# A change to a kernel

A Trainium2 kernel in Tile. Each change is traced through the code before it is run; then its result is given, and at the end why.

## The inputs

From the reference program:

~~~python
D_MODEL = 1024
BATCH = 1
SEQ = 256
DEPTH = 2
N_META = 16
CHUNK = 128
PAD = CHUNK
ROPE_THETA = 10000.0
EPS = 1e-6
LB_FLOOR = 1e-30
RET_HEADS = 4
RET_DK = 128
RET_DV = 256
HG_HEADS = 8
HG_DK = 128
HG_DV = 128
DA_HEADS = 8
DA_DH = 64
DA_DV = 2 * DA_DH
N_BRANCH = 3
BRANCH_WIDTH = 1024
D_FF = 2816
CONV_W = 3
Q_BLOCK = 128
MASK_VALUE = -1e30
RET_QK_W = RET_HEADS * RET_DK
RET_V_W = RET_HEADS * RET_DV
HG_K_W = HG_HEADS * HG_DK
HG_V_W = HG_HEADS * HG_DV
DA_QK_W = DA_HEADS * 2 * DA_DH
DA_V_W = DA_HEADS * DA_DV
IN_SPLITS = (RET_QK_W, RET_QK_W, RET_V_W, RET_V_W, HG_K_W, HG_K_W, HG_V_W, HG_V_W, DA_QK_W, DA_QK_W, DA_V_W, N_BRANCH * D_MODEL)
IN_WIDTH = sum(IN_SPLITS)
F32 = jnp.float32
kernel_name = 'hybrid_retention_hgrn2_diffattn_block'
_drawn_inputs = setup_inputs
def setup_inputs(seed: int = 0) -> dict:
    key = jax.random.key(seed)
    ks = jax.random.split(key, 16)
    def nrm(k, shape, scale):
        return jax.random.normal(k, shape, F32) * scale
    return {
        'x': nrm(ks[0], (BATCH, SEQ, D_MODEL), 1.0),
        'meta': nrm(ks[1], (N_META, D_MODEL), 1.0),
        'norm_mix_g': 1.0 + nrm(ks[2], (DEPTH, D_MODEL), 0.02),
        'w_in': nrm(ks[3], (DEPTH, D_MODEL, IN_WIDTH), D_MODEL ** -0.5),
        'w_branch': nrm(ks[4], (DEPTH, N_BRANCH, BRANCH_WIDTH, D_MODEL), BRANCH_WIDTH ** -0.5),
        'w_out': nrm(ks[5], (DEPTH, D_MODEL, D_MODEL), D_MODEL ** -0.5),
        'hg_lb': nrm(ks[6], (DEPTH, HG_K_W), 0.1),
        'da_lambda': nrm(ks[7], (DEPTH, 4, DA_DH), 0.1),
        'da_subln_g': 1.0 + nrm(ks[8], (DEPTH, DA_DV), 0.02),
        'norm_ffn_g': 1.0 + nrm(ks[9], (DEPTH, D_MODEL), 0.02),
        'w_ffn_in': nrm(ks[10], (DEPTH, D_MODEL, 2 * D_FF), D_MODEL ** -0.5),
        'ffn_conv_w': nrm(ks[11], (DEPTH, CONV_W, 2 * D_FF), CONV_W ** -0.5),
        'ffn_conv_b': nrm(ks[12], (DEPTH, 2 * D_FF), 0.01),
        'w_ffn_out': nrm(ks[13], (DEPTH, D_FF, D_MODEL), D_FF ** -0.5),
        'norm_final_g': 1.0 + nrm(ks[14], (D_MODEL,), 0.02),
    }
def setup_inputs(seed=0):
    import zlib
    import numpy as np
    out = dict(_drawn_inputs(seed))
    spreads = {}
    factors = {'da_subln_g': 4.753,
     'norm_ffn_g': 2.723,
     'ffn_conv_b': 5.683,
     'norm_final_g': 8.311,
     'hg_lb': 8.0}
    for name, (base, spread) in spreads.items():
        noise = np.random.default_rng([zlib.crc32(name.encode()), seed]).standard_normal(out[name].shape)
        drawn = base * np.exp(spread * noise) if base else spread * noise
        out[name] = __import__('jax').numpy.asarray(drawn.astype(out[name].dtype))
    for name, factor in factors.items():
        out[name] = (out[name] * factor).astype(out[name].dtype)
    return out
~~~

## The kernel

This version passes the check below. Parts that the changes do not touch are left out, as marked.

~~~python
import bisect
import heapq
import math
from contextlib import ExitStack
import numpy as np
import concourse.bass as bass
import concourse.tile as tile
from concourse import mybir
from concourse.bass_isa import ReduceOp
F32 = mybir.dt.float32
F32R = mybir.dt.float32r
U8 = mybir.dt.uint8
U16 = mybir.dt.uint16
AF = mybir.ActivationFunctionType
ALU = mybir.AluOpType
PSUM = bass.MemoryType.PSUM
ADD, SUB, MUL = ALU.add, ALU.subtract, ALU.mult
P = 128
DEPTH = 2
META = 16
SEQ = 256
T = META + SEQ
D = 1024
KD = D // P
FF = 2816
FK = FF // P
EPS = 1e-6
THETA = 10000.0
RET_HEADS, RET_DK = 4, 128
DA_DH = 64
MASKED = -1e30
LEVELS = (64, 32, 16, 8, 4, 2, 1)
TAIL = T - 2 * P
BANK = 512
CHUNK_TILES = 8
SLOTS = 14
RAWS, ROUNDED = 7, 5
LEAD = 6.0
MARGIN = 12.0
EARLY = 12.0
DEFER = 4
WARM = 11
MARKS = "+!*"
LATE = 3
ASIDE, LATER = 8, 6.0
AROUND = FK - 2
HOLD, PULL = 3.0, 8.0
SAFE = 1.0
SURE = 0.3
URGENT = 3
BASE = {"rq": 0, "rk": 4, "rv": 8, "rg": 16, "hq": 24, "hf": 32, "hi": 40, "hg": 48,
        "dq": 56, "dk": 64, "dv": 72, "m0": 80, "m1": 88, "m2": 96}
def _pairs(name, lo, hi):
    return [(name, j) for j in range(lo, hi)]
ORDER = (
# ... lines 56 to 74 left out
def _ktiles(name):
    return FK if name == "fo" else KD
def _ks(name):
    ks = list(range(_ktiles(name)))
    if name in BASE or name == "fi":
        return ks
    blocks = [ks[i : i + 4][::-1] for i in range(0, len(ks), 4)]
    if name == "wo":
        blocks[-1] = [5, 4, 7, 6]
    return sum(blocks, [])
# ... lines 85 to 106 left out
STREAM = sum(2 * _ktiles(n) for n, _ in ORDER if n[0] not in MARKS)
T0 = META - 2
FULL = ("rk", "rv", "hf", "hi", "dk", "dv")
def _moving(x, t0=0):
    return x.rearrange("p (two t) -> p t two", two=2)[:, t0 // 2 :, :]
def _stored(x, t0=0):
    if len(x.shape) == 2:
        return x.rearrange("p (two t) -> p two t", two=2)[:, :, t0 // 2 :]
    return x.rearrange("p a (two t) -> p a two t", two=2)[:, :, :, t0 // 2 :]
def _in_order(x):
    if len(x.shape) == 2:
        return x.rearrange("p (t two) -> p two t", two=2)
    return x.rearrange("p a (t two) -> p a two t", two=2)
def _took(columns):
    return max(0.1117, columns / 2400 + 0.0025)
def _rope_perm(d):
    out = []
    for q in range(d // 32):
        out += list(range(16 * q, 16 * q + 16))
        out += list(range(d // 2 + 16 * q, d // 2 + 16 * q + 16))
    return np.array(out)
def _columns(name, tile_):
    c = np.arange(tile_ * P, (tile_ + 1) * P)
    if name in ("rq", "rk"):
        return c[_rope_perm(128)]
    if name in ("dq", "dk"):
        p = _rope_perm(64)
        return c[np.concatenate([p, 64 + p])]
    return c
# ... lines 136 to 158 left out
def _rope_tables(d, reps):
    f = np.float32
    inv = f(THETA) ** (-np.arange(0, d, 2, dtype=f) / f(d))
    ang = np.arange(T, dtype=f)[None, :] * inv[:, None].astype(f)
    cos, sin = np.cos(ang).astype(f), np.sin(ang).astype(f)
    perm = _rope_perm(d)
    c = np.concatenate([cos, cos])[perm]
    s = np.concatenate([-sin, sin])[perm]
    return np.tile(c, (reps, 1)), np.tile(s, (reps, 1))
C_COS_R, C_SIN_R, C_COS_D, C_SIN_D, C_MASK, C_IDENT, C_OWN, C_DECT, C_FIRST, C_SUM, C_MAP, C_END = \
    np.cumsum([0, T, T, T, T, T, P, P, P, 4 * META, 4 * META, 2]).tolist()
def _constants():
# ... lines 171 to 178 left out
    def decay(keys, queries):
        gap = (queries[None, :] - keys[:, None]).astype(f)
        d = np.exp(lg[None, :, None] * np.maximum(gap, 0)[:, None, :]) * f(RET_DK ** -0.5)
        return np.where(gap[:, None, :] >= 0, d, 0).astype(f)
# ... lines 183 to 188 left out
    hd, m, q = k[:, None] // (2 * META), k[:, None] // META % 2, k[:, None] % META
    to, key = k[None, : 4 * META] // META, k[None, : 4 * META] % META
# ... lines 191 to 193 left out
    def level(s, keys, queries):
        q, key = np.arange(queries)[None, :], np.arange(keys)[:, None]
        return ((key // (2 * s) == q // s) & (key % (2 * s) < s)).astype(f)
    def odd(keys, queries):
        return (np.arange(keys)[:, None] == 2 * np.arange(queries)[None, :] + 1).astype(f)
    def even(keys, queries):
        return (np.arange(keys)[:, None] == np.arange(queries)[None, :] // 2 * 2).astype(f)
    lev = np.zeros((P, 2 * 64 + 192), f)
    block = [level(s, 32, 16) for s in LEVELS[2:6]] + [odd(32, 16), even(32, 32)]
    lev[:, :112] = np.tile(np.concatenate(block, axis=1), (4, 1))
# ... lines 204 to 206 left out
S_GM, S_GF, S_LB, S_SUB, S_CW, S_CB, S_END = np.cumsum(
    [0, DEPTH * KD, DEPTH * KD, DEPTH * 8, DEPTH, DEPTH * 3 * 2 * FK, DEPTH * 2 * FK]).tolist()
L_LAM, L_END = 5 * 64, 5 * 64 + DEPTH * 4 * DA_DH
def _small(norm_mix_g, norm_ffn_g, hg_lb, da_subln_g, ffn_conv_w, ffn_conv_b):
    def feat(a):
        a = a.reshape(-1, a.shape[-1] // P, P)
        return a.transpose(2, 0, 1).reshape(P, -1)
    parts = [feat(norm_mix_g), feat(norm_ffn_g), feat(hg_lb), feat(da_subln_g),
             feat(ffn_conv_w), feat(ffn_conv_b)]
    return np.ascontiguousarray(np.concatenate(parts, axis=1))
# ... lines 217 to 231 left out
    def __init__(self, engine, run, cost, key, func):
        self.engine, self.run, self.cost, self.key, self.func = engine, run, cost, key, func
        self.tiles, self.need, self.after, self.then, self.ready, self.fed, self.due = set(), 0, [], [], 0.0, 0.0, math.inf
class _Plan:
    LAG = {"pe": 0.20, "act": 0.13, "dve": 0.12, "pool": 0.15, "sp": 2.0}
    SAME = {"pe": 0.0, "act": 0.13, "dve": 0.12, "pool": 0.1, "sp": 0.0}
    FREE = 0.05
    SHARE = 0.35
    RELOAD = 8.0
    SWITCH = 1.3
    SETS = {AF.Exp: "le", AF.Ln: "le", AF.Silu: "silu", AF.Sigmoid: "sigmoid"}
    def __init__(self, tc):
        self.tc, self.nc = tc, tc.nc
        self.ops, self.seen, self.tag, self.room, self.same = [], {}, {}, {}, {}
        self.key = 0.0
        self.group = None
        self.psum = set()
        self.main = []
    def tile(self, pool, shape, dtype, tag, bufs, name):
        t = pool.tile(shape, dtype, tag=tag, name=name, bufs=bufs)
        n = t.tensor.name
        self.seen[n] = []
        if tag in ("main", "bank", "acc"):
            self.psum.add(n)
        self.tag[n] = tag
        self.room[tag] = bufs
        return t
    def own(self, *aps):
        name = aps[0].tensor.name
        self.seen[name] = []
        for ap in aps:
            self.same[ap.tensor.name] = name
    def _span(self, ap):
        step = ap.ap[0][0]
        lo = ap.offset % step
        hi = lo + 1 + sum((n - 1) * abs(s) for s, n in ap.ap[1:])
        if ap.tensor.name in self.psum:
            lo, hi = lo // BANK * BANK, -(-hi // BANK) * BANK
        if ap.dtype == U16:
            lo, hi = lo / 2, hi / 2
        return self.same.get(ap.tensor.name, ap.tensor.name), lo, hi
# ... lines 273 to 299 left out
    def hold(self, *tiles):
        for t in tiles:
            self.ops[-1].tiles.add(t.tensor.name)
    def queue(self, first, last):
        first.need += 1
        last.then.append(first)
    def in_turn(self, ops):
        taken, last = {}, {}
        for op in ops:
            for n in sorted(op.tiles):
                tag = self.tag[n]
                if n in taken:
                    self.queue(op, taken[n])
                    continue
                taken[n] = op
                if last.get(tag, op) is not op:
                    self.queue(op, last[tag])
                last[tag] = op
    def spread(self, ops, a, b):
        total = sum(o.cost + 0.25 for o in ops)
        at = 0.0
        for o in ops:
            o.key = a + (b - a) * at / total
            at += o.cost + 0.25
    def order(self):
# ... lines 325 to 334 left out
        held, out = set(), []
        engines = {"pe": 0.0, "act": 0.0, "dve": 0.0, "pool": 0.0, "sp": 0.0}
        later = {e: [] for e in engines}
        now = {e: [] for e in engines}
# ... lines 339 to 342 left out
        def push(op):
            nonlocal count
            count += 1
            heapq.heappush(later[op.engine], (op.ready, count, op))
# ... lines 347 to 349 left out
        def start(op, t):
            want = {}
            for n in op.tiles:
                if n not in held:
                    want[self.tag[n]] = want.get(self.tag[n], 0) + 1
            op.room = 0.0
            for tag, k in want.items():
                if len(free[tag]) < k:
                    return None
                op.room = max(op.room, sorted(free[tag])[k - 1])
            return max(t, op.room)
        def rank(op, t):
            if op.engine == "pe" and op not in mains:
                if max(op.fed, op.room) + SAFE > t:
                    return math.inf
                return op.key - PULL if beside and op.fed + SURE <= t else op.key + HOLD
            if op.due - reached < URGENT:
                return op.due - 1000.0
            late = 8.0 if op.func in self.SETS and self.SETS[op.func] != tables else 0.0
            return op.key + late
# ... lines 370 to 372 left out
        while len(out) < todo:
# ... lines 374 to 412 left out
            if e == "pool" and op.func is not None:
                if op.func != code:
                    code, t = op.func, max(t, engines[e] + self.RELOAD)
                engines["dve"] += self.SHARE * max(0.0, min(engines["dve"], t + cost) - t)
                sums.append((t, t + cost))
            if e == "dve":
                cost += self.SHARE * sum(max(0.0, min(b, t + cost) - max(a, t)) for a, b in sums[-2:])
            engines[e] = t + cost
# ... lines 421 to 443 left out
    def issue(self):
        order = [None] + self.order()
        with self.tc.manual_schedule():
            for op in order:
                if op is None:
                    self.nc.scalar.preload_act_table_set("natural_log_exp_and_others")
                else:
                    op.run()
class _Engine:
    def __init__(self, plan, engine, name, fixed, each):
        self.plan, self.engine, self.name, self.fixed, self.each = plan, engine, name, fixed, each
    def __getattr__(self, method):
        f = getattr(self.engine, method)
        def call(*args, **kw):
# ... lines 458 to 485 left out
            elif method == "dma_start":
                cost = self.fixed + self.each * n * outs[0].shape[0] + (0.7 if kw.get("transpose") else 0.0)
            self.plan.add(self.name, lambda: f(*args, **kw), cost, outs, ins, kind)
        return call
class _Weights:
    def __init__(self, plan, w, act, dve, sp):
        self.plan, self.w = plan, w
        self.act, self.dve, self.sp = act, dve, sp
        self.used = 0
        nc, size = plan.nc, 4 * CHUNK_TILES * P
        nc.alloc_sbuf_tensor("weights", [P, (RAWS + ROUNDED) * CHUNK_TILES * P], F32)
        base = nc.sbuf_base - (RAWS + ROUNDED) * size
        def place(name, i, dt):
            t = nc.alloc_sbuf_tensor_at(name, [P, CHUNK_TILES * P], dt, offset=base + i * size)
            return t.ap()
# ... lines 501 to 507 left out
    def next(self):
        c, i = divmod(self.used, CHUNK_TILES)
        self.used += 1
        if i == 0:
# ... lines 512 to 515 left out
            for p in range(pieces):
# ... lines 517 to 519 left out
                self.act.activation(hi[:, cols], raw[:, cols], AF.Copy)
                self.dve.tensor_tensor(out=lo[:, cols], in0=raw[:, cols], in1=hi[:, cols].bitcast(F32), op=SUB)
                for op in self.plan.ops[-2:]:
                    op.due = due
# ... lines 524 to 526 left out
    def chunk(self):
        for _ in range(CHUNK_TILES):
            self.next()
        return self.cut
def build(tc, a, depth=DEPTH, probe=None):
    with ExitStack() as ctx:
        plan = _Plan(tc)
        _trace(ctx, tc, plan, a, depth, probe or {})
        plan.issue()
    return plan
def _trace(ctx, tc, plan, a, depth, probe):
    nc = tc.nc
    act = _Engine(plan, nc.scalar, "act", 0.105, 0.833e-3)
    dve = _Engine(plan, nc.vector, "dve", 0.065, 1.052e-3)
    pe = _Engine(plan, nc.tensor, "pe", 0.0, 4 / 2400)
    pool = _Engine(plan, nc.gpsimd, "pool", 0.04, 0.85e-3)
    sync = _Engine(plan, nc.sync, "sp", 0.06, 4 / 360e3)
    act_queue = _Engine(plan, nc.scalar, "act", 0.06, 0.0)
    weights = _Weights(plan, a["w"], act, dve, sync)
    cp = ctx.enter_context(tc.tile_pool(name="cp", bufs=1))
    sp = ctx.enter_context(tc.tile_pool(name="sp", bufs=SLOTS))
    gp = ctx.enter_context(tc.tile_pool(name="gp", bufs=3))
    tp = ctx.enter_context(tc.tile_pool(name="tp", bufs=2))
    mp = ctx.enter_context(tc.tile_pool(name="mp", bufs=2, space=PSUM))
    bp = ctx.enter_context(tc.tile_pool(name="bp", bufs=2, space=PSUM))
    serial = [0]
    def new(pool_, shape, dt, tag, bufs, name):
        serial[0] += 1
        return plan.tile(pool_, shape, dt, tag, bufs, f"{name}_{serial[0]}")
    def fixed(shape, name, dt=F32):
        return new(cp, shape, dt, name, 1, name)
    def slot(name, dt=F32):
        return new(sp, [P, 4 * T], dt, "slot", SLOTS, name)
    def slot4(name, dt=F32):
        return slot(name, dt).rearrange("p (a t) -> p a t", a=4)
    def gate_tile(name):
        return new(gp, [P, KD, T], F32, "gate", 3, name)
    def temp(cols, tag, bufs=2):
        return new(tp, [P, cols], F32, tag, bufs, tag)
    def temp2(tag, bufs=2):
        return temp(2 * T, tag, bufs).rearrange("p (a t) -> p a t", a=2)
    def bank(name):
        return new(bp, [P, 512], F32, "bank", 2, name)
    def acc_bank(name):
        return new(bp, [P, 512], F32, "acc", 2, name)
    def tt(out, x, y, op):
        dve.tensor_tensor(out=out, in0=x, in1=y, op=op)
    def stt(out, x, s, y, op0, op1):
        dve.scalar_tensor_tensor(out=out, in0=x, scalar=s, in1=y, op0=op0, op1=op1)
    def ts(out, x, s1, s2, op0, op1=ALU.bypass):
        dve.tensor_scalar(out=out, in0=x, scalar1=s1, scalar2=s2, op0=op0, op1=op1)
    def pair(t, n=2):
        return t.unsqueeze(1).to_broadcast([t.shape[0], n, t.shape[1]])
    def note(name, t):
        if name in probe:
            sync.dma_start(probe[name], t)
# ... lines 583 to 601 left out
    plan.key = 18.0 + EARLY
    dve.tensor_copy(masks, once[:, :L_LAM])
    plan.key = -5.0
    def ones(value, name):
        t = fixed([P, P], name)
        pool.memset(t, value)
        return t
# ... lines 609 to 619 left out
    def x_tile(k, folded):
        return tuple(t[:, k % 4, :] for t in xs[1 if k >= 4 else 2 if folded else 0])
# ... lines 622 to 624 left out
    def lambda_init(li):
        return 0.8 - 0.6 * math.exp(-0.3 * li)
    def parameters():
# ... lines 628 to 633 left out
        tt(sm, e[:, 0], e[:, 1], ADD)
        dve.reciprocal(sm, sm)
        tt(e, e, pair(sm), MUL)
        tt(lbp[:, 0], e[:, 0], e[:, 0], SUB)
# ... lines 638 to 644 left out
        tt(pr, lp[:, :, 0, :], lp[:, :, 1, :], MUL)
        dve.tensor_reduce(out=sl, in_=pr, axis=mybir.AxisListType.X, op=ADD)
        act.activation(sl, sl, AF.Exp)
        for li in range(DEPTH):
# ... lines 649 to 653 left out
    def rsqrt(out, ms, scale=1.0):
        act.activation(out, ms, AF.Ln, bias=eps, scale=scale)
        act.activation(out, out, AF.Exp, scale=-0.5)
    class Norm:
        def __init__(self, g, first=0, adds=dve):
            self.g, self.first, self.adds = g, first, adds
            self.acc = temp2("sum", 1)[:, :, first:]
            self.rest = None
            self.folded = False
            self.pairs = 0
        def take(self, ks):
            for k in ks:
                hi, lo = (_stored(t) for t in x_tile(k, False))
                x = _in_order(h[:, k, :])
                act.activation(hi, x, AF.Identity, scale=self.g[:, k : k + 1])
                stt(lo, x, self.g[:, k : k + 1], hi.bitcast(F32), MUL, SUB)
        def square(self, ks):
            x = h[:, ks[0] : ks[-1] + 1, self.first :]
            if ks[0] == 0:
                act.activation(self.acc, x, AF.Square)
                return
            sq = temp2("two_c", 1)[:, : len(ks), self.first :]
            act.activation(sq, x, AF.Square)
            if ks[-1] == KD - 1 and len(ks) == 1:
                self.rest = sq[:, 0, :]
            else:
                acc = self.acc[:, : len(ks), :]
                self.adds.tensor_tensor(out=acc, in0=acc, in1=sq, op=ADD)
        def mean(self):
            tt(self.acc[:, 0, :], self.acc[:, 0, :], self.acc[:, 1, :], ADD)
            if self.adds is pool:
                self.ps = bank("ms")[:, self.first : T]
                pe.matmul(self.ps, ones_d, self.acc[:, 0, :], start=True, stop=True)
        def finish(self):
            if self.rest is None:
                self.mean()
            else:
                tt(self.acc[:, 0, :], self.acc[:, 0, :], self.rest, ADD)
            if self.adds is pool:
                rsqrt(rstd[:, self.first :], self.ps)
                return
            total = self.acc[:, 1, :]
            pool.partition_all_reduce(total, self.acc[:, 0, :], P, ReduceOp.add)
            rsqrt(rstd[:, self.first :], total, 1.0 / D)
# ... lines 698 to 713 left out
    def le_set():
        silus = [op for op in plan.ops if op.func == AF.Silu]
        op = plan.add("act", None, 0.0, [], [], AF.Ln)
        for before in silus:
            plan.queue(op, before)
    clock = [0.0]
    ahead = []
    def products(xs, name, j, t0=0):
# ... lines 722 to 725 left out
        tiles = turns.pop(0)
        main = lambda: new(mp, [P, 2, 512], F32, "main", 2, "main")[:, :, t0:T]
        if name == "fi" and j < AROUND and j % 2:
            ps = {j: [bank("fi")[:, t0:T], acc_bank("fi")[:, t0:T]]}
# ... lines 730 to 743 left out
            def run(o=to[i, f], wh=wh, wl=wl, hi=hi, lo=lo, first=not begun, last=left[i, f] == 0):
                nc.tensor.matmul(o, wh, hi, start=first, stop=False)
                nc.tensor.matmul(o, wh, lo, start=False, stop=False)
                nc.tensor.matmul(o, wl, hi, start=False, stop=last)
# ... lines 748 to 754 left out
    def evacuate(out, ps):
        factor = pair(rstd[:, T - ps.shape[2] :])
        if norm.folded:
            act.activation(out, ps, AF.Copy)
        elif norm.adds is pool and norm.pairs == 1:
            act.activation(out, ps, AF.Copy)
            plan.key += 2.0
            pool.tensor_tensor(out=out, in0=out, in1=factor, op=MUL)
        else:
            tt(out, ps, factor, MUL)
    def rotate(out, ps, table):
        t0 = T - ps.shape[2]
        sh = temp2("two_c", 1)[:, :, t0:]
        dve.stream_shuffle(sh, ps, mask=[(i + 16) % 32 for i in range(32)])
        tt(out, ps, pair(const[:, 2 * table * T + t0 : (2 * table + 1) * T]), MUL)
        tt(sh, sh, pair(const[:, (2 * table + 1) * T + t0 : (2 * table + 2) * T]), MUL)
        tt(out, out, sh, ADD)
    def both_tails(t, outer=None):
        dims = [list(t.ap[0]), [P, 2]] + ([outer] if outer else []) + [[1, TAIL]]
        return bass.AP(t.tensor, t.offset + P, dims)
    def split(hi, lo, x):
        act.activation(hi, x, AF.Copy)
        tt(lo, x, hi.bitcast(F32), SUB)
    def weave(hi, lo, x, t0):
        split(_stored(hi, t0), _stored(lo, t0), _in_order(x))
    def planes(name, n):
        return new(tp, [P, 4 * T], U16, "vsrc", 4, name)[:, : 2 * n].rearrange("p (i x) -> p i x", i=2)
    def to_tokens(src, vt, e):
        apart, turned = planes("apart", 4 * P), planes("turned", 4 * P)
        halves = lambda t, i: t.bitcast(U16).rearrange("p a (x two) -> p a x two", two=2)[:, :, :, i]
        top = vt if isinstance(vt, tuple) else None
        for i in range(2):
# ... lines 787 to 802 left out
    def flip(out, x):
        t = planes("turned", 2 * P)
        apart, turned = (t[:, i].rearrange("p (i x) -> p i x", i=2) for i in range(2))
        halves = lambda t, i: t.bitcast(U16).rearrange("p (x two) -> p x two", two=2)[:, :, i]
        for i in range(2):
            act.activation(apart[:, i], halves(x, i), AF.Copy)
        for i in range(2):
            sync.dma_start(turned[:, i].rearrange("p (b x) -> p b x", x=P), apart[:, i], transpose=True)
        for i in range(2):
            act.activation(halves(out, i), turned[:, i], AF.Copy)
    def tail_tokens(tails):
        vs = temp(P, "vs", 4)
        plan.key += 1.0
        flip(vs, tails)
        return vs
    def inverse(r, sq, n):
        pool.partition_all_reduce(r, sq, P, ReduceOp.add)
        rsqrt(r, r, 1.0 / n)
    def apart_values(name):
        cut = [slot(name, F32R) for _ in range(2)]
        rest = slot(name)
        return [(x[:, :BANK], x[:, BANK : 2 * BANK], rest[:, b * BANK : (b + 1) * BANK]) for b, x in enumerate(cut)]
    def two_parts(x):
        hi, lo = (new(tp, [P, T], F32R, tag, 2, tag)[:, : x.shape[1]] for tag in ("kt", "near"))
        weave(hi, lo, x, 0)
        return _moving(hi), _moving(lo)
    def thrice(o, v, ec, hi, lo, alone=False):
        wh, wl = (t[:, ec] for t in v[:2])
        def run():
            nc.tensor.matmul(o, wh, hi, start=True, stop=False)
            nc.tensor.matmul(o, wh, lo, start=False, stop=False)
            nc.tensor.matmul(o, wl, hi, start=False, stop=alone)
        plan.add("pe", run, 3 * _took(o.shape[-1]), [o], [wh, wl, hi, lo])
    def split_blocks(name, blocks, t0):
        his, los = [], []
        for x in blocks:
            hi, lo = slot4(name + "hi", F32R), slot4(name + "lo", F32R)
            weave(hi, lo, x[:, :, t0:], t0)
            his.append(hi)
            los.append(lo)
        return lambda k: (his[k // 4][:, k % 4, :], los[k // 4][:, k % 4, :])
    for li in range(depth):
        last = li == depth - 1
# ... lines 846 to 859 left out
        def ret_tail():
            q, k = (st[n][:, :, 2 * P :].unsqueeze(1).to_broadcast([P, 2, 4, TAIL]) for n in ("rq", "rk"))
            ks = temp(P, "tw")
            twice = lambda t: t.rearrange("p (e h t) -> p e h t", e=2, h=4)
            act.activation(twice(ks), k, AF.Copy)
            s1 = bank("s1")[:, :P]
# ... lines 866 to 915 left out
            for e in range(2):
                g = gate[:, hd * 2 + e, t0:]
                tt(g, g, r[:, t0:], MUL)
        def hg_heads():
            hs = range(4)
            tail = slice(2 * P, T)
            halves = lambda t, s, end=2 * P: t[:, :, :end].rearrange("p h (n two s) -> p h n two s", two=2, s=s)
            right = lambda t, s: halves(t, s, t.shape[2])[:, :, :, 1, :]
            tokens = lambda c, t: slice(c * P + 32 * t, c * P + 32 * t + 32)
            def fill(out, mask, x):
                s = out.shape[3]
                mask = mask.rearrange("p (n s) -> p n s", s=s).unsqueeze(1).to_broadcast([P, 8, 16 // s, s])
                dve.copy_predicated(out, mask, x.rearrange("p g (n s) -> p g n s", s=s))
            def blocks(calls, outs, ins):
                def run():
                    for o, keys, x in calls:
                        nc.tensor.matmul(o, keys, x, start=True, stop=True)
                plan.add("pe", run, 0.02 * len(calls) + 0.2, outs, ins)
            class Half:
                def __init__(self, b):
                    self.b = b
                    self.k, self.q, self.total = st[f"hf{b}"], st[f"hq{b}"], st[f"he{b}"]
                def begin(self):
                    col = lambda t, hd: t[:, li, 4 * self.b + hd : 4 * self.b + hd + 1]
                    k, q, total = self.k, self.q, self.total
                    for hd in hs:
                        ts(total[:, hd, :], total[:, hd, :], col(keep, hd), col(floor, hd), MUL, ADD)
                        ts(k[:, hd, :], k[:, hd, :], col(keep, hd), None, MUL)
                    self.at = slot4("at")
                    self.kt = temp(T, "kt")[:, : 4 * 4 * TAIL].rearrange("p (l h t) -> p l h t", l=4, h=4)
                    self.qt = qt = temp(12 * TAIL, "qt")
                    self.qt1, self.qt2 = (qt[:, c : c + 64].rearrange("p (h t) -> p h t", h=4) for c in (0, 64))
                    self.qt4, self.qt8 = (qt[:, c : c + 32].rearrange("p (h t) -> p h t", h=4) for c in (128, 160))
                    self.am = temp(4 * TAIL, "am", 3)
                    self.near = temp(T, "near")[:, : 8 * 32].rearrange("p (g t) -> p g t", g=8)
                    pool.memset(self.at[:, :, :P], 0.0)
                    pool.memset(self.am, 0.0)
                    pool.memset(self.near, 0.0)
                    self.extra = slot("extra")
                    self.odd = odd = self.extra[:, : 8 * P].rearrange("p (h c t) -> p h c t", h=4, c=2)
                    act.activation(self.qt2[:, :, 8:], right(q[:, :, tail], 1)[:, :, :, 0], AF.Copy)
                    act.activation(odd[:, :, :, 64:], q[:, :, : 2 * P].rearrange("p h (c n two) -> p h c n two", c=2, two=2)[:, :, :, :, 1], AF.Copy)
                    tt(right(q, 1), right(q, 1), right(total, 1), MUL)
                    self.room, self.at0 = slot("tot"), 0
                def quarters(self, out, x):
                    return [(out[32 * t : 32 * t + 32, 2 * hd + c], self.k[:, hd, c * P + 32 * t : c * P + 32 * t + 32], x(hd, c, t))
                            for hd in hs for c in range(2) for t in range(4)]
                def calls(self, s, pl):
                    k, q, odd = self.k, self.q, self.odd
                    wide = self.wide = pl[:, 256 * self.b : 256 * self.b + 256].rearrange("p (g t) -> p g t", g=8)
                    some = self.some = pl[:, 128 * self.b : 128 * self.b + 128].rearrange("p (g t) -> p g t", g=8)
                    if s == 1:
                        return self.quarters(wide, lambda hd, c, t: q[:, hd, tokens(c, t)]), [k, q]
                    if s == 2:
                        return self.quarters(wide.rearrange("p g (two t) -> p g two t", two=2),
                                             lambda hd, c, t: odd[:, hd, c, :].rearrange("p (two t) -> p two t", two=2)[:, :, 16 * t : 16 * t + 16]), [k, odd]
                    if s < 32:
                        return self.quarters(some.rearrange("p g (n s) -> p g n s", s=s), lambda hd, c, t: right(q[:, hd : hd + 1, tokens(c, t)], s)[:, 0]), [k, q]
                    if s == 32:
                        far = self.far = some.rearrange("p (h two) t -> p h (two t)", two=2)
                        return [(far[64 * n + 32 * c : 64 * n + 32 * c + 32, hd], k[:, hd, c * P + 64 * n : c * P + 64 * n + 32],
                                 q[:, hd, c * P + 64 * n + 32 : c * P + 64 * n + 64]) for hd in hs for n in range(2) for c in range(2)], [k, q]
                    far = self.far = pl[:, : 4 * 80].rearrange("p (h t) -> p h t", h=4)
                    calls = []
                    for hd in hs:
                        keys = lambda t: k[:, hd, t : t + 32]
                        lanes = [slice(t, t + 32) for t in range(0, P, 32)]
                        calls += [(far[lanes[t], hd, :64], keys(t // 2 * P + t % 2 * 32), q[:, hd, t // 2 * P + 64 : t // 2 * P + P]) for t in range(4)]
                        calls += [(far[lanes[t], hd, 64:], keys(P + 32 * t), self.last_q[:, hd, :] if t < 2 else q[:, hd, tail]) for t in range(4)]
                    return calls, [k, q, self.last_q]
                def ahead(self, s):
                    q = self.q
                    if s == 2:
                        act.activation(self.odd[:, :, :, :64].rearrange("p h c (n s) -> p h c n s", s=2),
                                       q[:, :, : 2 * P].rearrange("p h (c n two s) -> p h c n two s", c=2, two=2, s=2)[:, :, :, :, 1, :], AF.Copy)
                    elif s == 4:
                        self.at2 = self.extra[:, 4 * TAIL : 4 * (P + 2 * TAIL)].rearrange("p (h t) -> p h t", h=4)
                        pool.memset(self.at2, 0.0)
                    elif s == 32:
                        for t in range(4):
                            here = slice(32 * t, 32 * t + 32)
                            for c, to in enumerate((self.at, self.at2)):
                                act.activation(to[here, :, here], self.near[here].rearrange("p (h c) t -> p h c t", c=2)[:, :, c, :], AF.Copy)
                    elif s == 64:
                        self.last_q = self.extra[:, : 4 * TAIL].rearrange("p (h t) -> p h t", h=4)
                        tt(self.last_q, q[:, :, tail], self.total[:, :, 3:4].to_broadcast([P, 4, TAIL]), MUL)
                def behind(self, i, s):
                    k, q, at, near, wide, total = self.k, self.q, self.at, self.near, self.wide, self.total
                    if s == 1:
                        dve.copy_predicated(near, lev[:, 80:112].unsqueeze(1).to_broadcast([P, 8, 32]), wide)
                    elif s == 2:
                        fill(right(near, 2), lev[:, 48:64], wide[:, :, :16])
                        fill(right(near, 1), lev[:, 64:80], wide[:, :, 16:])
                    elif s < 32:
                        fill(right(near, s), lev[:, 16 * (i - 2) : 16 * (i - 1)], self.some)
                    elif s == 32:
                        for n in range(2):
                            for c in range(2):
                                x = self.far[64 * n + 32 * c : 64 * n + 32 * c + 32]
                                to = (at, self.at2)[c][64 * n : 64 * n + 32, :, 64 * n + 32 : 64 * n + 64]
                                if c:
                                    act.activation(to, x, AF.Copy)
                                else:
                                    dve.tensor_copy(to, x)
                    else:
                        far = self.far
                        dve.tensor_copy(at[:64, :, 64:P], far[:64, :, :64])
                        act.activation(self.at2[:64, :, 64:P], far[64:, :, :64], AF.Copy)
                        act.activation(self.at2[:, :, P:], far[:, :, 64:], AF.Copy)
                    if s <= 8:
# ... lines 1026 to 1028 left out
                        else:
                            to = {2: self.qt2[:, :, :8], 4: self.qt4, 8: self.qt8}[s]
                            act.activation(to.rearrange("p h (n s) -> p h n s", s=s), right(q[:, :, tail], s), AF.Copy)
                    end = 2 * P if s > 8 else T
                    n = end // (2 * s)
                    both = total[:, :, : 2 * n].rearrange("p h (n two) -> p h n two", two=2)
                    first = both[:, :, :, 0:1]
                    if s == 1:
                        qr = q.rearrange("p h (n two) -> p h n two", two=2)
                        tt(qr, qr, first.to_broadcast([P, 4, n, 2]), MUL)
                    else:
                        qr = halves(q, s, end)[:, :, :, 1, :]
                        tt(qr, qr, first.to_broadcast([P, 4, n, s]), MUL)
                    kl = halves(k, s, end)[:, :, :, 0, :]
                    tt(kl, kl, both[:, :, :, 1:2].to_broadcast([P, 4, n, s]), MUL)
                    self.total = self.room[:, self.at0 : self.at0 + 4 * n].rearrange("p (h n) -> p h n", h=4)
                    self.at0 += 4 * n
                    tt(self.total.unsqueeze(3), first, both[:, :, :, 1:2], MUL)
                def end(self):
                    k, q, kt, qt = self.k, self.q, self.kt, self.qt
                    pm = acc_bank("pm")
                    for i, cols in enumerate((slice(0, 128), slice(128, 192))):
                        pe.matmul(pm[:, cols], kt[:, 2 * i : 2 * i + 2].rearrange("p l h t -> p (l h t)"), qt[:, cols], start=True, stop=True)
                    amh = self.am[:64].rearrange("p (h t) -> p h t", h=4)
                    dve.copy_predicated(self.am[:64], inner[:, :64], pm[:64, :64])
                    low = pm[64:, 64:128].rearrange("p (h t) -> p h t", h=4)
                    for s, c, x in ((2, 64, low[:, :, :8]), (1, 96, low[:, :, 8:]), (4, 128, pm[:64, 128:160]), (8, 160, pm[64:, 160:192])):
                        if s > 2:
                            x = x.rearrange("p (h t) -> p h t", h=4)
                        split_q = lambda t: t.rearrange("p h (n s) -> p h n s", s=s)
                        lm = inner[:, c : c + 32].rearrange("p (h t) -> p h t", h=4)
                        dve.copy_predicated(right(amh, s), split_q(lm), split_q(x))
                    tt(q[:, :, tail], q[:, :, tail], self.total[:, :, 1:2].to_broadcast([P, 4, TAIL]), MUL)
                    for g in range(2):
                        px = bank("px")[:, : 2 * (P + TAIL)].rearrange("p (h t) -> p h t", h=2)
                        for j in range(2):
                            pe.matmul(px[:, j, :], k[:, 2 * g + j, :P], q[:, 2 * g + j, P:], start=True, stop=True)
                        act.activation(self.at[:, 2 * g : 2 * g + 2, P:], px, AF.Copy)
            two = [Half(b) for b in range(2)]
            for x in two:
                x.begin()
            for i, s in reversed(list(enumerate(LEVELS))):
                for x in two:
                    x.ahead(s)
                banks = [bank("lev") for _ in range(2 if s == 64 else 1)]
                calls, ins = [], []
                for x, pl in zip(two, banks * (3 - len(banks))):
                    mine, read = x.calls(s, pl)
                    calls += mine
                    ins += read
                blocks(calls, banks, ins)
                for x in two:
                    x.behind(i, s)
            for x in two:
                x.end()
            return [lambda x=x: hg_outputs(x.b, x.am, x.at, x.at2) for x in two]
        def hg_outputs(b, am, at, at2):
            vt = st[f"hvt{b}"]
            pt = bank("ht")[:, : 4 * TAIL]
            pe.matmul(pt, st[f"hvs{b}"], am, start=True, stop=True)
            inside = temp(4 * TAIL, "am", 3)
            act.activation(inside, pt, AF.Copy)
            for hd in range(4):
                g = st["hg"][:, 4 * b + hd, t0:]
                o = acc_bank("ho")
                ec = slice(hd * P, hd * P + P)
                thrice(o[:, t0:T], vt, ec, *two_parts(at[:, hd, t0:]))
                pe.matmul(o[:, P:T], vt[2][:, ec], at2[:, hd, :], start=False, stop=True)
                tt(o[:, 2 * P : T], o[:, 2 * P : T], inside[:, hd * TAIL : (hd + 1) * TAIL], ADD)
                sq = temp(T, "hsq", 3)
                act.activation(sq[:, t0:], o[:, t0:T], AF.Square)
                tt(g, o[:, t0:T], g, MUL)
                r = temp(T, "hr", 3)
                inverse(r[:, t0:], sq[:, t0:], P)
                tt(g, g, r[:, t0:], MUL)
        def da_first(b):
            q, k = st[f"dq{b}"], st[f"dk{b}"]
            scale = DA_DH ** -0.5
            x = temp(T + P + TAIL, "wts")
            qs, p, w = x[:, :P], x[:, P : P + 4 * META], x[:, 2 * P : 3 * P]
            nm, sm, cf = (x[:, 3 * P + i : 3 * P + i + 1] for i in range(3))
            pool.memset(qs, 0.0)
            for m in range(2):
                half = slice(64 * m, 64 * m + 64)
                act.activation(qs.rearrange("p (h m q) -> p h m q", h=4, m=2)[half, :, m, :], q[half, :, :META], AF.Copy)
            pool.memset(w, 0.0)
            turned = x[:, T : T + P]
            s = bank("ds")
            pe.matmul(s[:, : 4 * META].rearrange("p (h k) -> p h k", h=4), qs, k[:, :, :META], start=True, stop=True)
            dve.tensor_tensor_reduce(out=p, in0=s[:, : 4 * META], in1=const[:, C_FIRST:C_SUM], scale=1.0,
                                     scalar=-3e38, op0=ADD, op1=ALU.max, accum_out=nm)
            ts(nm, nm, -scale, None, MUL)
            act.activation(p, p, AF.Exp, bias=nm, scale=scale, accum_out=sm)
            dve.reciprocal(cf, sm)
            tt(cf, cf, fmap[:, li : li + 1], MUL)
            dve.tensor_reduce(out=w[:, :META], in_=p.rearrange("p (h k) -> p k h", h=4), axis=mybir.AxisListType.X, op=ADD)
            ts(w[:, :META], w[:, :META], cf, None, MUL)
            flip(turned, w)
# ... lines 1127 to 1130 left out
        def da_scores(b, heads):
            q, k = st[f"dq{b}"], st[f"dk{b}"]
            banks = [[bank("ds") for _ in range(2)], [acc_bank("ds") for _ in range(2)]]
            sb = [[temp(2 * T, tag) for tag in ("two_a", "two_b")] for _ in heads]
            tiles = ((META + P, T, 0), (META, META + P, T))
            def scores():
                for hd, ss in zip(heads, banks):
                    for q0, nk, at in tiles:
                        for m in range(2):
                            half = slice(64 * m, 64 * m + 64)
                            nc.tensor.matmul(ss[m][:, at : at + nk], q[half, hd, q0 : q0 + P], k[half, hd, :nk], start=True, stop=True)
            plan.add("pe", scores, 1.75, [x[:, : T + P + META] for ss in banks for x in ss],
                     [x[:, hd, :] for x in (q, k) for hd in heads])
            plan.hold(*sum(sb, []))
            return [(ss, p, temp(12, "dm")) for ss, p in zip(banks, sb)]
        def da_pair(b, heads):
            scale = DA_DH ** -0.5
# ... lines 1148 to 1151 left out
            for (ss, sb, _), (nm, _, _) in zip(lanes, parts):
                for i, m, cols in pairs:
                    mask = const[:, C_MASK + T - (cols.stop - cols.start) : C_MASK + T]
                    dve.tensor_tensor_reduce(out=sb[m][:, cols], in0=ss[m][:, cols], in1=mask, scale=1.0,
                                             scalar=-3e38, op0=ADD, op1=ALU.max, accum_out=nm[:, i, m : m + 1])
                ts(nm, nm, -scale, None, MUL)
            for hd, (_, sb, _), (nm, sm, cf) in zip(heads, lanes, parts):
                da_rest(b, hd, sb, nm, sm, cf, tiles)
        def da_rest(b, hd, sb, nm, sm, cf, tiles):
            vt, out = st[f"dvt{b}"], st[f"da{b}"]
            scale = DA_DH ** -0.5
            for i, (q0, nk, at) in enumerate(tiles):
                for m in range(2):
                    p = sb[m][:, at : at + nk]
                    act.activation(p, p, AF.Exp, bias=nm[:, i, m : m + 1], scale=scale, accum_out=sm[:, i, m : m + 1])
            dve.reciprocal(cf, sm)
            tt(cf[:, :, 1], cf[:, :, 1], nlam[:, li : li + 1].to_broadcast([P, 2]), MUL)
            for i, (q0, nk, at) in enumerate(tiles):
# ... lines 1170 to 1175 left out
            apart, turned = planes("apart", 3 * P), planes("turned", 3 * P)
            halves = lambda t, i: t.bitcast(U16).rearrange("p (x two) -> p x two", two=2)[:, :, i]
            for i in range(2):
                for c, n, at in ((0, 2 * P, P), (T, P, 0)):
# ... lines 1180 to 1192 left out
        def sub_norm(out, o):
            n = o.shape[1]
            sq = temp(T, "hsq", 3)[:, :n]
            act.activation(sq, o, AF.Square)
            act.activation(out, o, AF.Copy, scale=subg[:, li : li + 1])
            r = temp(T, "hr", 3)[:, :n]
            inverse(r, sq, P)
            tt(out, out, r, MUL)
        def da_tail(b):
# ... lines 1202 to 1204 left out
            w = temp(P, "tw")
            blocks = lambda t: t.rearrange("p (h t) -> p h t", t=TAIL)
            tt(blocks(w), pair(turned[:, P - TAIL : P], 8), blocks(const[:, C_OWN : C_OWN + P]), MUL)
            x = acc_bank("do")[:, :P]
# ... lines 1209 to 1214 left out
        def behind(f, until, apart=1, after=1):
            plan.group = ops = []
            rest = f()
            plan.group = None
            plan.in_turn(ops)
            mine = chains.setdefault(until[:2], [])
            mine.append((ops, after))
            if len(mine) > apart:
                before, which = mine[-1 - apart]
                plan.queue(ops[0], before[-which])
            jobs.append((until, clock[0], ops))
            return rest
        def settle(name):
            mine = [x for x in jobs if x[0] == name]
            jobs[:] = [x for x in jobs if x[0] != name]
            n = len(mine)
            for i, (_, begin, ops) in enumerate(mine):
                begin = max(begin, mine[0][1])
                span = clock[0] - MARGIN - begin
                step = span / (n + 1)
                plan.spread(ops, begin + i * step, begin + (i + 2) * step if n > 1 else begin + span)
        def block(name):
            if name not in st:
                st[name] = slot4(name)
            return st[name]
        def values(ps, vt, e):
            src = temp2("vsrc", 4)
            evacuate(src, ps)
            plan.key += 2.0
            to_tokens(src, vt, e)
            return src
        def residual():
# ... lines 1247 to 1250 left out
            for g, (t, c) in enumerate(((0, 0), (0, 1), (1, 0))):
                apart, turned = planes("apart", 4 * P), planes("turned", 4 * P)
                halves = lambda x, i: x.bitcast(U16).rearrange("p k (x two) -> p k x two", two=2)[:, :, :, i]
                for i in range(2):
                    act.activation(apart[:, i].rearrange("p (k x) -> p k x", k=4), halves(h[:, 4 * c : 4 * c + 4, META + t * P : META + (t + 1) * P], i), AF.Copy)
# ... lines 1256 to 1260 left out
        def final():
# ... lines 1262 to 1269 left out
            sq, old = st["sq"], st["old"]
            tokens = slice(META + P, T)
            plan.key = clock[0] - 1.0
            for k in range(4):
                pe.matmul(accs[1][1][:, k * P : (k + 1) * P], h[:, 4 + k, tokens], ident, is_transpose=True, start=k == 0, stop=False)
            cost = 3 * _took(BANK)
            groups = [(t, c) for t in range(2) for c in range(2)]
# ... lines 1277 to 1289 left out
                def run(o=o, wh=wh, wl=wl, gh=gh, gl=gl, first=k == 0 and not turned, end=k == FK - 1):
                    nc.tensor.matmul(o, gh, wh, start=first, stop=False)
                    nc.tensor.matmul(o, gl, wh, start=False, stop=False)
                    nc.tensor.matmul(o, gh, wl, start=False, stop=end)
# ... lines 1294 to 1314 left out
        for name, j in ORDER:
            if name == "+ret":
                behind(ret_tail, "ret", 2)
                for hd in range(RET_HEADS):
                    behind(lambda: ret_head(hd), "ret", 2)
            elif name == "+hg":
                st["hgo"] = behind(hg_heads, "hg")
            elif name in ("+hgoa", "+hgob"):
                behind(st["hgo"]["ab".index(name[4])], "hgo" + name[4])
            elif name in ("+daa", "+dab"):
                b = "ab".index(name[3])
                st[f"da{b}"] = slot4("da")
                behind(lambda: da_first(b), "da", 2)
                for g in range(2):
                    behind(lambda: da_pair(b, (2 * g, 2 * g + 1)), "da", 2, 8)
                behind(lambda: da_tail(b), "da", 2)
            elif name[0] == "!":
                settle(name[1:])
# ... lines 1333 to 1345 left out
            if name in BASE:
                lo = 0 if name in FULL else t0
                ps = products(lambda k: x_tile(k, norm.folded), name, j, lo)
                if name in ("rg", "hg", "m0", "m1", "m2"):
                    if j == 0:
# ... lines 1351 to 1418 left out
            elif name == "wo":
                hi, lo = st["yhi"], st["ylo"]
                ps = products(lambda k: (hi[k // 4][:, k % 4, :], lo[k // 4][:, k % 4, :]), name, j, t0)
                tt(h[:, both, t0:], h[:, both, t0:], ps, ADD)
                if j == 0:
# ... lines 1424 to 1428 left out
            elif name == "fi":
                ps = products(lambda k: x_tile(k, norm.folded), name, j, t0)
                first = META if last else 0
                if j % 4 == 0:
# ... lines 1433 to 1451 left out
                for f in range(2):
                    ft = j + f * FK
                    w = lambda i: small[:, S_CW + (li * 3 + i) * 2 * FK + ft : S_CW + (li * 3 + i) * 2 * FK + ft + 1]
                    bias = small[:, S_CB + li * 2 * FK + ft : S_CB + li * 2 * FK + ft + 1]
                    act.activation(c[:, f, first:], u[f][:, first - t0 :], AF.Identity, bias=bias, scale=w(2))
# ... lines 1457 to 1466 left out
            else:
                hi, lo = st["ghi"], st["glo"]
                ps = products(lambda k: (hi[k // 4][:, k % 4, :], lo[k // 4][:, k % 4, :]), name, j)
                if j == 0:
                    norm = Norm(small[:, S_GM + (li + 1) * KD : S_GM + (li + 2) * KD])
# ... lines 1472 to 1485 left out
def kernel(**inputs):
# ... lines 1487 to 1491 left out
    for name, v in arrays.items():
        feed[f"in_{name}"] = v
        args[name] = nc.dram_tensor(f"in_{name}", v.shape, mybir.dt.from_np(v.dtype), kind="ExternalInput").ap()
    args["out"] = nc.dram_tensor("out", (P, 2 * D), F32, kind="ExternalOutput").ap()
# ... lines 1496 to 1501 left out
~~~

## The check

Each version is built for the chip and then run in the instruction-level simulator with its race detector on. The run must end, and the outputs must be finite and agree with the reference within bounds. A version can fail by a data race, a semaphore race, a deadlock, NaN or inf, wrong values, a read of memory that it has not written, or a refusal by the build. The simulator fills memory that was never written with NaN and refuses most reads of bytes that still belong to an earlier tile. Tile gives a tile its slot at its first write; tiles of one tag take their slots in the order in which the code first writes them, while other ready work may be reordered; a deadlock over slots is found when the kernel is built.

## Change 1, to the kernel above

~~~diff
--- before.py
+++ after.py
@@ -957,8 +957,8 @@
                     act.activation(odd[:, :, :, 64:], q[:, :, : 2 * P].rearrange("p h (c n two) -> p h c n two", c=2, two=2)[:, :, :, :, 1], AF.Copy)
                     tt(right(q, 1), right(q, 1), right(total, 1), MUL)
                     self.room, self.at0 = slot("tot"), 0
-                def quarters(self, out, x):
-                    return [(out[32 * t : 32 * t + 32, 2 * hd + c], self.k[:, hd, c * P + 32 * t : c * P + 32 * t + 32], x(hd, c, t))
+                def quarters(self, out, x, n=32):
+                    return [(out[32 * t : 32 * t + n, 2 * hd + c], self.k[:, hd, c * P + 32 * t : c * P + 32 * t + n], x(hd, c, t))
                             for hd in hs for c in range(2) for t in range(4)]
                 def calls(self, s, pl):
                     k, q, odd = self.k, self.q, self.odd
@@ -970,7 +970,7 @@
                         return self.quarters(wide.rearrange("p g (two t) -> p g two t", two=2),
                                              lambda hd, c, t: odd[:, hd, c, :].rearrange("p (two t) -> p two t", two=2)[:, :, 16 * t : 16 * t + 16]), [k, odd]
                     if s < 32:
-                        return self.quarters(some.rearrange("p g (n s) -> p g n s", s=s), lambda hd, c, t: right(q[:, hd : hd + 1, tokens(c, t)], s)[:, 0]), [k, q]
+                        return self.quarters(some.rearrange("p g (n s) -> p g n s", s=s), lambda hd, c, t: right(q[:, hd : hd + 1, tokens(c, t)], s)[:, 0], 32 - s), [k, q]
                     if s == 32:
                         far = self.far = some.rearrange("p (h two) t -> p h (two t)", two=2)
                         return [(far[64 * n + 32 * c : 64 * n + 32 * c + 32, hd], k[:, hd, c * P + 64 * n : c * P + 64 * n + 32],
@@ -1071,6 +1071,8 @@
                 for x in two:
                     x.ahead(s)
                 banks = [bank("lev") for _ in range(2 if s == 64 else 1)]
+                if s in (4, 8, 16):
+                    dve.memset(banks[0][:, : 2 * P], 0.0)
                 calls, ins = [], []
                 for x, pl in zip(two, banks * (3 - len(banks))):
                     mine, read = x.calls(s, pl)
~~~

### Trace

1. Hunks in order.
- Hunk 1: `quarters` gains `n=32`; the output partitions become `32*t : 32*t+n` and the stationary key columns `c*P+32*t : c*P+32*t+n`.
- Hunk 2: the `s < 32` branch passes `n = 32 - s`. It is reached for s = 4, 8, 16, because s = 1 and 2 return earlier. So n = 28, 24, 16. It touches `some` in the PSUM tile `bank("lev")`, tag "bank", 2 slots.
- Hunk 3: for s in (4, 8, 16), `dve.memset(banks[0][:, : 2 * P], 0.0)` is traced before `blocks(...)`.

2. Shapes. The loop `reversed(list(enumerate(LEVELS)))` runs (i, s) = (6,1), (5,2), (4,4), (3,8), (2,16), (1,32), (0,64). For s=4, t=0: output partitions 0..27, keys `[128, 28]`, moving operand `right(q..., 4)` of 4×4 = 16 columns. For s=8, t=2: partitions 64..87, 24 key columns. For s=16, t=3: partitions 96..111, 16 key columns. Output partition count equals key column count in each case. Starts are 0, 32, 64, 96, the positions that the Trainium skill's page "TensorE: Matmul & The Clock Gate" requires for a column tile. The calls with s=1 and s=2 keep n=32.

3. Are needed scores dropped? The mask is `level(s, 32, 16)`: `(key // (2 * s) == q // s) & (key % (2 * s) < s)`, tiled four times over the partitions. `block` holds LEVELS[2:6] = 16, 8, 4, 2 at columns 0, 16, 32, 48. `lev[:, 16 * (i - 2) : 16 * (i - 1)]` gives 32:48 for s=4, 16:32 for s=8, 0:16 for s=16, which match.
- s=4: dropped keys 28..31, key % 8 = 4..7, not below 4.
- s=8: dropped keys 24..31, key % 16 = 8..15, not below 8.
- s=16: dropped keys 16..31, key % 32 ≥ 16.
Every dropped row has mask 0, so `copy_predicated` in `fill` takes nothing from it. The largest kept keys, 27, 23 and 15, are all below n.

4. Is unwritten PSUM read? `fill(right(near, s), ..., self.some)` reads all 128 partitions. `some = pl[:, 128 * self.b : 128 * self.b + 128]` spans columns 0..127 for b=0 and 128..255 for b=1, and `banks * (3 - len(banks))` gives both halves `banks[0]`. The memset writes columns 0..255 on all 128 partitions under the same tile, so the rows the matmuls skip hold 0.0 written by this tile. The coverage is exact. The tail lines of `behind` under `if s <= 8` are partly left out; the printed ones read `q`, not the bank.

5. Legality of the memset. The Trainium skill's page "PSUM — Partial Sum Buffer" allows VectorE writes of 4-byte dtypes; the tile is F32 and the engine is `dve`, not GpSimd. The offset is column 0 of the bank.

6. Written bits. Each call is `start=True, stop=True`. By the same page, such a matmul clears bits over bank × quadrant but leaves data, and overwrites its own outputs. The page warns that inactive partitions of a written quadrant get the bit set with data untouched. That matters only for a later matmul without the first flag. None follows into this tile, and a VectorE read ignores the bits. Rows 28..31 and the like stay 0.0.

7. Ordering memset → matmuls → `fill`. `blocks(calls, banks, ins)` declares the whole bank as output, and `_span` rounds PSUM spans to `BANK` for tag "bank", so the memset (0..512 after rounding) overlaps it. The lines of `call` and `add` that classify operands are left out. `pool.memset(self.at[:, :, :P], 0.0)` uses the same positional form ahead of later writers. Once issued in trace order, Tile derives the write-after-write wait from VectorE to TensorE and the read wait back to VectorE. VectorE neighbours are the `tt` lines of the previous `behind` and the next `fill`; the memset has no SBUF input and shares no bytes with the `tt` lines.

8. Slots. The first writer of the "lev" tile is now the memset. `in_turn` sets `taken[n]` to the memset, queues it behind `last["bank"]` (the previous level's `blocks`), and queues this level's `blocks` and fills behind it via `self.queue(op, taken[n])`. Can a cycle form? With 2 slots, the s=4 tile needs the s=1 slot or another freed one. Its last reader is the `copy_predicated` of s=1, traced earlier and not dependent on the memset. After the memset, the matmuls need only `k` and `q` from the previous `behind`, which take no "bank" slot. The tile is held somewhat longer, and `start` returns None while no slot is free. The rest of `order` is left out.

9. Space: no tile is added; nothing is removed, so no wait is lost.

10. Weighing. No certain fault appears. The riskiest new access is `fill` reading partitions the matmuls no longer write; the memset over `[:, : 2 * P]` closes it, and the mask keeps values unchanged. A residual possibility is a slot deadlock from the shifted schedule, then a build refusal of 28- or 24-column tiles. The forecast is a pass.

Verdict before the run: it passes the check (chance of passing: 85 in 100).

### Result

The version passed the check.

## Why change 1 passed

A near version read memory that it had not written, or went out of bounds:

~~~text
RuntimeError: Attempt to read data for psum tensor lev_66_157 (id: 13) accessed memory that's potentially conflicting with
  - lev_64_155 (line 251, 
~~~

From that version to this one:

~~~diff
--- before.py
+++ after.py
@@ -1072,4 +1072,6 @@
                     x.ahead(s)
                 banks = [bank("lev") for _ in range(2 if s == 64 else 1)]
+                if s in (4, 8, 16):
+                    dve.memset(banks[0][:, : 2 * P], 0.0)
                 calls, ins = [], []
                 for x, pl in zip(two, banks * (3 - len(banks))):
~~~

The exposed place is `fill(right(near, s), lev[:, 16 * (i - 2) : 16 * (i - 1)], self.some)`, which reads all 128 partitions of the "lev" tile. With `n = 32 - s`, the matmuls for s = 4, 8, 16 write only 28, 24 and 16 partitions of each 32. The line `dve.memset(banks[0][:, : 2 * P], 0.0)` writes columns 0..255 on all partitions under the new tile, exactly the two `some` ranges 0..127 and 128..255.

The deciding rule comes from the check: most reads of bytes that still belong to an earlier tile are refused. The near version lacks the memset and stopped on a read of `lev_66_157` conflicting with `lev_64_155`. The message names neither instruction nor level. It is likely the first `fill` at s=4, on rows 28..31 of a quadrant, in the slot that the s=1 tile had filled.

Before the change, `quarters` wrote all 32 rows, which protected the same `fill`. The zeros survive the matmuls: the Trainium skill's page "PSUM — Partial Sum Buffer" states that a first matmul clears bits, not data. Values hold because `level` is 0 wherever `key % (2 * s) >= s`, which includes every dropped row. On a chip the mask would likely discard the stale rows too (not run).

The trace in hindsight. Step 4 decided it: the memset covers the rows that `fill` reads and the matmuls skip, and step 3 shows the mask ignores them. One detail of step 8 is false: `last["bank"]` is the previous level's `blocks` only at s=4. `in_turn` sets `last[tag]` to the op that first takes a tile, so at s=8 and s=16 it is the previous level's memset. This does not change the verdict. The counts 28, 24, 16, the mask columns and the largest kept keys 27, 23, 15 all recompute. Step 7 rested on the left-out lines of `call` and `add`, and partly on the passing `pool.memset` form. Step 8 rested on the left-out part of `order`. The result settles both residual doubts of step 10: the build accepted the 28- and 24-column tiles and found no slot deadlock. The run showed no race around the memset; chip behaviour was not run.

To carry over. When a change narrows the partitions that matmuls write into a PSUM tile, check whether a later reader still spans all partitions, even a masked `copy_predicated`. If it does and is not narrowed too, the skipped rows must be written under the same tile first, and, unless the value written there is the one the result needs, the mask must be zero on them.
